# Splitting one late output store on the Pool queue into row ranges, with a new readiness rule for stores

A Trainium2 kernel in Tile, reviewed for correctness before it was run.

## The reference

~~~python
import numpy as np
def setup_inputs():
    batch, heads, seq, dim = 8, 12, 512, 64
    depth = int(np.log2(seq))
    return {
        "Q": np.random.randn(batch, heads, seq, dim).astype(np.float32),
        "K": np.random.randn(batch, heads, seq, dim).astype(np.float32),
        "V": np.random.randn(batch, heads, seq, dim).astype(np.float32),
    }
def reference(Q: np.ndarray, K: np.ndarray, V: np.ndarray) -> np.ndarray:
    batch, heads, seq, dim = Q.shape
    scale = 1.0 / np.sqrt(dim)
    mask = np.zeros((seq, seq))
    for i in range(seq):
        mask[i, i] = 1
        parent = i
        while parent > 0:
            parent = (parent - 1) // 2
            mask[i, parent] = 1
    scores = np.einsum('bhqd,bhkd->bhqk', Q, K) * scale
    scores = scores + (1 - mask) * (-1e9)
    weights = np.exp(scores - np.max(scores, axis=-1, keepdims=True))
    weights = weights / (np.sum(weights, axis=-1, keepdims=True) + 1e-10)
    return np.einsum('bhqk,bhkd->bhqd', weights, V).astype(np.float32)
import numpy as _np_drawn
_drawn = setup_inputs
def setup_inputs():
    _np_drawn.random.seed(105976188)
    return _drawn()
~~~

## The kernel before

This version passed the check below.

~~~python
from contextlib import ExitStack
import numpy as np
import ml_dtypes
import concourse.bass as bass
import concourse.tile as tile
from concourse import bass_utils, mybir
from concourse._compat import with_exitstack
CODE = 2048.0
CODE_ROWS = 40
NOUT = 11
BEHIND = 56
UNITS = (
    ("A", 0), ("B", 0), ("L", 3), ("L", 1), ("A", 3), ("B", 3),
    ("T", 0), ("T", 3), ("T", 2), ("T", 1),
    ("A", 2), ("B", 2), ("L", 0), ("L", 2), ("A", 1), ("B", 1),
)
ROWS = {"T": 0, "L": 32, "A": 64, "B": 96}
WUNITS = (
    ("A", 3), ("B", 3), ("L", 1), ("L", 3), ("A", 0), ("B", 0),
    ("T", 1), ("T", 3), ("T", 0), ("T", 2),
    ("A", 2), ("B", 2), ("L", 0), ("L", 2), ("A", 1), ("B", 1),
)
MIXED = {1: 0, 3: 1, 0: 2, 2: 3}
LEAVES = {3: 0, 0: 1, 2: 2, 1: 3}
TOP = 6
TILE2 = (0, 12, 10, 2)
WTILE2 = (2, 12, 10, 0)
SELF = (2, 3, 2, 3)
ORDER = (2, 0, 3, 1)
PLACE = (1, 3, 0, 2)
VTILE = ((0, 0), (1, 0), (2, 0), (1, 1), (2, 1))
WVTILE = ((0, 0), (1, 0), (1, 1), (2, 0), (2, 1))
def _psum_unit(u):
    return 9 * (u % 2) + u // 2
def _slot_layout(t):
    found = sorted((_psum_unit(u), ROWS[kind]) for u, (kind, s) in enumerate(UNITS) if s == t)
    return [r for _, r in found], [u for u, _ in found]
def _rows(kind, parity):
    if parity and kind in "AB":
        return 64 + "AB".index(kind) + 2 * np.arange(32)
    return ROWS[kind] + np.arange(32)
def _nodes(u0, units=UNITS, parity=False):
    return np.concatenate([4 * _rows(kind, parity) + t for kind, t in units[u0:u0 + 4]])
def _path(n):
    return [1.0 if c == "1" else -1.0 for c in bin(n + 1)[3:]]
def _mask_codes():
    k1 = np.zeros((64, 128), np.float32)
    q1 = np.zeros((64, 4, 128), np.float32)
    k2 = np.zeros((64, 128), np.float32)
    q2 = np.zeros((64, 4, 128), np.float32)
    k1w = np.zeros((64, 128), np.float32)
    k2w = np.zeros((64, 128), np.float32)
    def key(codes, row, bits, col, node):
        path = _path(node)
        assert len(path) <= bits
        codes[row:row + len(path), col] = np.array(path) * CODE
        codes[row + bits, col] = -len(path) * CODE
    def query(codes, row, bits, col, node):
        path = _path(node)[:bits]
        codes[(slice(row, row + len(path)),) + col] = path
        codes[(row + bits,) + col] = 1.0
    for c, node in enumerate(_nodes(TOP)):
        key(k1, 0, 7, c, node)
    for c, node in enumerate(_nodes(TOP, WUNITS)):
        key(k1w, 0, 7, c, node)
    for t in range(4):
        for c, node in enumerate(_nodes(TILE2[t])):
            key(k2, 10 * t, 9, c, node)
        for c, node in enumerate(_nodes(WTILE2[t], WUNITS, True)):
            key(k2w, 10 * t, 9, c, node)
        for p in range(128):
            node = 4 * p + t
            query(q1, 0, 7, (PLACE[t], p), node)
            if p >= 32:
                query(q2, 10 * (SELF[t] if p < 64 else t), 9, (PLACE[t], p), node)
    return np.concatenate([k1, q1.reshape(64, -1), k2, q2.reshape(64, -1), k1w, k2w], axis=1)
EYE = ((0, 1, 2), (2, 3, 2), (6, -2, -1), (0, 3, 2), (1, 2, 1))
def _eye_twice():
    return np.concatenate([np.eye(128, dtype=np.float32)] * 2, axis=1)
@with_exitstack
def kernel_body(
    ctx: ExitStack,
    tc: tile.TileContext,
    Q: bass.AP,
    K: bass.AP,
    V: bass.AP,
    out: bass.AP,
):
    nc = tc.nc
    B, H, S, D = Q.shape
    P = nc.NUM_PARTITIONS
    assert S == 512 and D == 64 and P == 128 and (B * H) % 4 == 0
    scale = float(1.0 / np.sqrt(D))
    NH = B * H
    NQ = NH // 4
    NP = 2 * NQ
    WIDE = 8
    KB, VB, VO = 8, 16, 8
    assert NH % VB == 0
    fp32 = mybir.dt.float32
    bf16 = mybir.dt.bfloat16
    int32 = mybir.dt.int32
    AF = mybir.ActivationFunctionType
    ALU = mybir.AluOpType
    Qr = Q.rearrange("b h (p t) d -> p (b h) (t d)", t=4)
    Kr = K.rearrange("b h (p t) d -> p (b h) (t d)", t=4)
    Qw, Kw = [
        x.rearrange("b (h2 hp) (r s) d -> (hp r) (b h2) (s d)", hp=2, s=8) for x in (Q, K)
    ]
    Vr = V.rearrange("b h (p t) d -> p (b h) (t d)", t=4)
    Or = out.rearrange("b h (p t) d -> p (b h) (t d)", t=4)
    perm_dram = nc.inline_tensor(_eye_twice().astype(ml_dtypes.bfloat16), name="tree_eye")
    code_dram = nc.inline_tensor(
        _mask_codes()[0:CODE_ROWS].astype(ml_dtypes.bfloat16), name="tree_codes"
    )
    ctx.enter_context(tc.manual_schedule())
    consts = ctx.enter_context(tc.tile_pool(name="consts", bufs=1))
    loads = ctx.enter_context(tc.tile_pool(name="loads", bufs=4))
    vloads = ctx.enter_context(tc.tile_pool(name="vloads", bufs=3))
    work = ctx.enter_context(tc.tile_pool(name="work", bufs=4))
    etpool = ctx.enter_context(tc.tile_pool(name="etpool", bufs=3))
    small = ctx.enter_context(tc.tile_pool(name="small", bufs=4))
    opool = ctx.enter_context(tc.tile_pool(name="opool", bufs=NOUT))
    psS = ctx.enter_context(tc.tile_pool(name="psS", bufs=1, space=bass.MemoryType.PSUM))
    psT = ctx.enter_context(tc.tile_pool(name="psT", bufs=1, space=bass.MemoryType.PSUM))
    psO = ctx.enter_context(tc.tile_pool(name="psO", bufs=1, space=bass.MemoryType.PSUM))
    ptile = consts.tile([P, 256], bf16)
    codes = consts.tile([P, 1536], bf16)
    first = {}
    for name, src in (("K", Kr), ("Q", Qr)):
        first[name] = consts.tile([P, 2, 4, D], fp32, name=f"first{name}")
    def first_load(eng, name, src):
        eng.dma_start(
            out=first[name][:, :, :, :].rearrange("p h t d -> p h (t d)"), in_=src[:, 0:2, :]
        )
    first_load(nc.sync, "K", Kr)
    nc.scalar.dma_start(out=ptile[:, :], in_=perm_dram.ap())
    first_load(nc.scalar, "Q", Qr)
    nc.sync.dma_start(out=codes[0:CODE_ROWS, :], in_=code_dram.ap())
    eye = ptile[:, 0:256]
    def eye_blocks(first, x, y):
        return bass.AP(
            eye.tensor, eye.offset + 32 * first,
            [list(eye.ap[0]), [32 * x, 2], [32 * y, 2], [1, 32]],
        )
    qperm, *perms = [eye_blocks(*e) for e in EYE]
    k1code = codes[:, 0:128]
    q1code = codes[:, 128:640]
    k2code = codes[:, 640:768]
    q2code = codes[:, 768:1280]
    k1wide = codes[:, 1280:1408]
    k2wide = codes[:, 1408:1536]
    idle = consts.tile([P, 512], bf16)
    nc.vector.memset(idle[:, :], 0.0)
    warm = small.tile([P, 1], fp32, name="warm")
    nc.vector.memset(warm[:, :], 0.0)
    nc.scalar.activation(out=warm[:, :], in_=warm[:, :], func=AF.Exp, scale=scale)
    nc.scalar.copy(out=codes[64:64 + CODE_ROWS, 0:1280], in_=codes[0:CODE_ROWS, 0:1280])
    NV = 2
    NE = 3
    vts, e2s = [], []
    for n in range(NE):
        e2_n = consts.tile([P, 2, 4, 128], bf16, name=f"e2_{n}")
        nc.vector.memset(e2_n[:, :, :, 0:32], 0.0)
        e2s.append(e2_n)
    for n in range(NV):
        vt_n = [
            consts.tile([P, VB, k, D + 2], bf16, name=f"vt{n}_{part}")
            for part, k in enumerate((1, 2, 2))
        ]
        for vt_part in vt_n:
            nc.vector.memset(vt_part[:, :, :, D:D + 1], 1.0)
        vts.append(vt_n)
    qsts, ksts, vsts = {}, {}, {}
    issued = {(name, h) for name in ("kst", "qst") for h in (0, 1)}
    qTs, kTs, kqs, obs, ets, ofs = {}, {}, {}, {}, {}, {}
    ktp = psT.tile([P, 32, 32], bf16, name="ktp")
    qtp = psT.tile([P, 32, 32], bf16, name="qtp")
    def load(kept, pool, name, size, src, h0, n):
        b = h0 // size
        issued.update((name, h) for h in range(h0, h0 + n))
        if b not in kept:
            kept[b] = pool.tile([P, size, 4, D], bf16, name=name)
        return nc.gpsimd.dma_start(
            out=kept[b][:, h0 % size:h0 % size + n, :, :].rearrange("p h t d -> p h (t d)"),
            in_=src[:, h0:h0 + n, :],
        )
    def load_qk(kept, name, narrow, wide, h0, n):
        if h0 < 2 * WIDE:
            return load(kept, loads, name, KB, narrow, h0, n)
        b = h0 // KB
        issued.update((name, h) for h in range(h0, h0 + n))
        if b not in kept:
            kept[b] = loads.tile([P, KB, 4, D], bf16, name=name)
        return nc.gpsimd.dma_start(
            out=kept[b][:, h0 % KB:h0 % KB + n, :, :].rearrange(
                "p (g x) t d -> p g (x t d)", x=2
            ),
            in_=wide[:, h0 // 2:(h0 + n) // 2, :],
        )
    def load_k(h0, n):
        return load_qk(ksts, "kst", Kr, Kw, h0, n)
    def load_q(h0, n):
        return load_qk(qsts, "qst", Qr, Qw, h0, n)
    def head(i, a):
        return 2 * i + a if i < WIDE else 4 * (i // 2) + i % 2 + 2 * a
    def load_v(h0, n):
        assert h0 + n <= VB
        issued.update((part, h) for part in ("upper", "even", "odd") for h in range(h0, h0 + n))
        return load(vsts, vloads, "vst", VB, Vr, h0, n)
    def load_rows(o, *names):
        if o not in vsts:
            vsts[o] = vloads.tile([P, VB, 4, D], bf16, name="vst")
        for name in names:
            p0, n, row, step = {"even": (0, 32, 64, 2), "odd": (32, 32, 65, 2), "upper": (64, 64, 0, 1)}[name]
            issued.update((name, h) for h in range(VB * o, VB * o + VB))
            nc.gpsimd.dma_start(
                out=vsts[o][p0:p0 + n, :, :, :].rearrange("p h t d -> p h (t d)"),
                in_=Vr[row:row + step * (n - 1) + 1:step, VB * o:VB * o + VB, :],
            )
    def needs(part, o, h0, h1, *names):
        assert all((name, VB * o + h) in issued for name in names for h in range(h0, h1)), (part, o)
        issued.update(("vt", part, VB * o + h) for h in range(h0, h1))
    def stepped(src, step):
        return bass.AP(
            src.tensor, src.offset, [list(src.ap[0]), list(src.ap[1]), [step * D, 2], [1, D]]
        )
    def spread(copy, o, part, h0, h1):
        vt, vst = vts[o % NV], vsts[o]
        if o:
            h = slice(h0, h1)
            if part in range(6, 10):
                needs(part, o, h0, h1, "upper")
                j = part - 6
                src = vst[64:96, h, WUNITS[TOP + j][1], :]
                dst = vt[0][32 * j:32 * j + 32, h, 0, 0:D]
            elif part == "M":
                needs(part, o, h0, h1, "upper", "even", "odd")
                src, dst = vst[:, h, 2:4, :], vt[2][:, h, :, 0:D]
            elif part == "X":
                assert all(("vt", "M", VB * o + k) in issued for k in range(h0, h1))
                needs(part, o, h0, h1, "upper")
                src, dst = vst[96:128, h, 0:2, :], vt[2][64:96, h, :, 0:D]
            elif part == "Y":
                needs(part, o, h0, h1, "even", "odd")
                src, dst = vst[0:64, h, 0:2, :], vt[1][64:128, h, :, 0:D]
            else:
                needs(part, o, h0, h1, "upper")
                q, slot = {"Z0": (0, 1), "Z1": (32, 3)}[part]
                src = stepped(vst[96:128, h, slot, :], -1)
                dst = vt[1][q:q + 32, h, :, 0:D]
        elif part < 4:
            needs(part, o, h0, h1, "upper")
            pair, slot, step = ((2, 0, 3), (2, 2, -1), (1, 3, -3), (1, 1, 1))[part]
            src = stepped(vst[32:64, h0:h1, slot, :], step)
            dst = vt[pair][32 * part:32 * part + 32, h0:h1, :, 0:D]
        elif part < 6:
            needs(part, o, h0, h1, "even", "odd")
            r = part - 4
            src = vst[64:128, h0:h1, r:3 + r:2, :]
            dst = vt[1 + r][64 * r:64 * r + 64, h0:h1, :, 0:D]
        else:
            needs(part, o, h0, h1, "upper")
            j = part - 6
            src = vst[0:32, h0:h1, UNITS[TOP + j][1], :]
            dst = vt[0][32 * j:32 * j + 32, h0:h1, 0, 0:D]
        if copy != nc.vector.tensor_copy:
            dst, src = dst.bitcast(int32), src.bitcast(int32)
        return copy(out=dst, in_=src)
    PARTS = ((0, 1, 2, 3, 4, 5, 6, 7, 8, 9), ("M", "X", "Y", "Z0", "Z1", 6, 7, 8, 9))
    def spread_top(o, h0=0, h1=VB):
        for part in range(6, 10):
            spread(nc.gpsimd.tensor_copy, o, part, h0, h1)
    def spread_pool(*pieces):
        for piece in pieces:
            spread(nc.gpsimd.tensor_copy, *piece)
    q1wide, q2wide = [q.rearrange("p (c u) -> p u c", u=2) for q in (q1code, q2code)]
    def transpose_one(dst, i, a, t, units, st, perm):
        step = units[1] - units[0]
        if units[2] - units[1] == step:
            dst = dst[64 * a:64 * a + 64, units[0]:units[3] + 1:step, :]
        else:
            gap = units[2] - units[0]
            dst = dst[64 * a:64 * a + 64, units[0]:units[0] + 2 * gap, :].rearrange(
                "p (x y) c -> p x y c", x=2
            )[:, :, 0:2, :]
        h = head(i, a)
        nc.tensor.transpose(out=dst, in_=st[h // KB][:, h % KB, t, :], identity=perm)
    def narrow_copy(i, k, src):
        src = bass.AP(src.tensor, src.offset, [list(src.ap[0]), [32, 8], [9 * 32, 2], [1, 32]])
        nc.vector.tensor_copy(
            out=kqs[i][:, k, 0:16, :].rearrange("p (x y) c -> p x y c", y=2), in_=src
        )
    def narrow_k(i):
        for t in range(4):
            for a in range(2):
                transpose_one(ktp, i, a, t, _slot_layout(t)[1], ksts, perms[t])
        kqs[i] = kq = work.tile([P, 2, 20, 32], bf16, name="kq")
        kTs[i] = kq[:, 0, 0:16, :]
        qTs[i] = kq[:, 1, 0:16, :].rearrange("p (t u) c -> p t (u c)", t=4)
        narrow_copy(i, 0, ktp)
    def narrow_q(i):
        for x, t in enumerate(ORDER):
            for a in range(2):
                transpose_one(
                    qtp, i, a, t, [2 * x, 2 * x + 1, 2 * x + 9, 2 * x + 10], qsts, qperm,
                )
        narrow_copy(i, 1, qtp)
    def columns(src, first, *dims):
        src = src[:, first:first + 1]
        return bass.AP(src.tensor, src.offset, [list(src.ap[0])] + [list(d) for d in dims])
    def slots(st, i):
        return st[2 * i // KB].rearrange("p (g x) t d -> p g (x t) d", x=2)
    def wide_k(i):
        kp = ktp.rearrange("p u c -> p (u c)")
        st = slots(ksts, i)
        for u in range(2):
            for t in range(4):
                mixed = 64 * MIXED[t] + 32 * u
                leaves = 512 + 64 * LEAVES[t] + 32 * u
                for a in range(2):
                    nc.tensor.transpose(
                        out=columns(
                            kp[64 * a:64 * a + 64, :], mixed, (256, 2), (leaves - mixed, 2), (1, 32)
                        ),
                        in_=st[:, 2 * i % KB // 2 + a, 4 * u + t, :],
                        identity=ptile[:, 0:128],
                    )
        kk = work.tile([P, 2, 20, 32], bf16, name="kq")
        flat = kk.rearrange("p b u c -> p (b u c)")
        for b in range(2):
            kTs[i + b] = kk[:, b, :, :]
        nc.vector.tensor_copy(
            out=columns(flat, 32 * TOP, (640, 2), (32, 4), (2, 16), (1, 2)),
            in_=columns(kp, 0, (256, 2), (64, 4), (1, 16), (32, 2)),
        )
        nc.vector.tensor_copy(
            out=columns(flat, 64, (320, 4), (32, 2), (2, 16), (1, 2)),
            in_=columns(kp, 16, (128, 4), (64, 2), (1, 16), (32, 2)),
        )
        nc.vector.tensor_copy(
            out=columns(flat, 0, (320, 4), (128, 2), (1, 64)),
            in_=columns(kp, 512, (128, 4), (64, 2), (1, 64)),
        )
    def wide_q(i):
        qp = qtp.rearrange("p u c -> p (u c)")
        halves = qp.rearrange("p (b c) -> p b c", b=2)
        st = slots(qsts, i)
        for u in range(2):
            for x, t in enumerate(ORDER):
                c = 256 * u + 64 * x
                for a in range(2):
                    nc.tensor.transpose(
                        out=halves[64 * a:64 * a + 64, :, c:c + 64],
                        in_=st[:, 2 * i % KB // 2 + a, 4 * u + t, :],
                        identity=ptile[:, 0:128],
                    )
        qq = work.tile([P, 2, 20, 32], bf16, name="kq")
        for b in range(2):
            qTs[i + b] = qq[:, b, 0:16, :].rearrange("p (t u) c -> p t (u c)", t=4)
        nc.vector.tensor_copy(
            out=qq[:, :, 0:16, :].rearrange("p b u c -> p b (u c)"), in_=halves
        )
    def turn(name, i):
        heads = [head(i + b, a) for b in range(2 if i >= WIDE else 1) for a in range(2)]
        assert all((name, h) in issued for h in heads), (name, i)
        {"kst": (narrow_k, wide_k), "qst": (narrow_q, wide_q)}[name][i >= WIDE](i)
        return i + (2 if i >= WIDE else 1)
    def keys(i, a, u):
        return kTs[i][64 * a:64 * a + 64, u:u + 4, :].rearrange("p u c -> p (u c)")
    def scores1(i):
        sp = psS.tile([P, 2, 512], fp32, name="s1")
        for a in range(2):
            nc.tensor.matmul(
                out=sp[:, a, :],
                lhsT=(k1code if i < WIDE else k1wide)[64 * a:64 * a + CODE_ROWS, :],
                rhs=(q1code[64 * a:64 * a + CODE_ROWS, :] if i < WIDE
                     else q1wide[64 * a:64 * a + CODE_ROWS, :, :]),
                start=True, stop=False,
            )
        for a in range(2):
            nc.tensor.matmul(
                out=sp[:, a, :], lhsT=keys(i, a, TOP),
                rhs=qTs[i][64 * a:64 * a + 64, :, :].rearrange("p t c -> p (t c)"),
                start=False, stop=True,
            )
        et = etpool.tile([P, 2, 4, 128], bf16, name="e1")
        nc.scalar.activation(
            out=et[:, :, :, :].rearrange("p a t c -> p (a t c)"),
            in_=sp[:, :, :].rearrange("p a c -> p (a c)"),
            func=AF.Exp, scale=scale,
        ) if i < WIDE else nc.scalar.activation(
            out=et[:, :, :, :].rearrange("p a t (r u) -> p a (t r) u", u=2),
            in_=sp[:, :, :].rearrange("p a (u c) -> p a c u", u=2),
            func=AF.Exp, scale=scale,
        )
        ets[i] = et
    def scores2_wide(i):
        sp = psS.tile([P, 2, 4, 128], fp32, name="s2")
        flat = sp[:, :, :, :].rearrange("p a t c -> p a (t c)").rearrange(
            "p a (u c) -> p a u c", u=2
        )
        qT = qTs[i].rearrange("p t c -> p (t c)").rearrange("p (u c) -> p u c", u=2)
        for a in range(2):
            nc.tensor.matmul(
                out=flat[:, a, :, :].rearrange("p u (t c) -> p u t c", t=4)[:, :, :, 16:64],
                lhsT=k2wide[64 * a:64 * a + CODE_ROWS, :],
                rhs=q2wide[64 * a:64 * a + CODE_ROWS, :, :].rearrange(
                    "p u (t c) -> p u t c", t=4
                )[:, :, :, 16:64],
                start=True, stop=False,
            )
        for t, lo, hi in ((2, 16, 96), (0, 96, 128), (3, 144, 224), (1, 224, 256)):
            for a in range(2):
                nc.tensor.matmul(
                    out=flat[:, a, :, lo:hi], lhsT=keys(i, a, WTILE2[t]),
                    rhs=qT[64 * a:64 * a + 64, :, lo:hi], start=False, stop=t == 1,
                    skip_group_check=t in (2, 3),
                )
        for a in range(2):
            nc.scalar.activation(
                out=e2s[i % NE][:, a, :, 32:128].rearrange("p t (r u) -> p t r u", u=2),
                in_=flat[:, a, :, :].rearrange("p u (t r) -> p t r u", t=4)[:, :, 16:64, :],
                func=AF.Exp, scale=scale,
            )
    def scores2(i):
        if i >= WIDE:
            return scores2_wide(i)
        sp = psS.tile([P, 2, 4, 128], fp32, name="s2")
        flat = sp[:, :, :, :].rearrange("p a t c -> p a (t c)")
        for a in range(2):
            nc.tensor.matmul(
                out=sp[:, a, :, 32:128], lhsT=k2code[64 * a:64 * a + CODE_ROWS, :],
                rhs=q2code[64 * a:64 * a + CODE_ROWS, :].rearrange(
                    "p (t c) -> p t c", t=4
                )[:, :, 32:128],
                start=True, stop=False,
            )
        for t, lo, hi in ((2, 32, 192), (0, 192, 256), (3, 288, 448), (1, 448, 512)):
            for a in range(2):
                nc.tensor.matmul(
                    out=flat[:, a, lo:hi], lhsT=keys(i, a, TILE2[t]),
                    rhs=qTs[i][64 * a:64 * a + 64, :, :].rearrange("p t c -> p (t c)")[:, lo:hi],
                    start=False, stop=t == 1, skip_group_check=t in (2, 3),
                )
        nc.scalar.activation(
            out=e2s[i % NE][:, :, :, 32:128].rearrange("p a t c -> p (a t) c"),
            in_=sp[:, :, :, 32:128].rearrange("p a t c -> p (a t) c"),
            func=AF.Exp, scale=scale,
        )
    def values(i):
        if i < NP - 1:
            obs[i] = ob = psO.tile([P, 2, 512], fp32, name="ob")
        else:
            obs[i] = ob = psS.tile([P, 2, 512], fp32, name="s1")
        e1, e2, vt = ets[i], e2s[i % NE], vts[(head(i, 0) // VB) % NV]
        vtile = VTILE if i < WIDE else WVTILE
        assert all(("vt", n, head(i, a)) in issued for n in PARTS[i >= WIDE] for a in range(2))
        def product(e, a, t, tile_v, lo=0, hi=128, **flags):
            nc.tensor.matmul(
                out=ob[lo:hi, a, 65 * t:65 * t + 65],
                lhsT=e[:, a, PLACE[t], lo:hi],
                rhs=vt[vtile[tile_v][0]][:, head(i, a) % VB, vtile[tile_v][1], 0:D + 1],
                **flags,
            )
        def halves(a):
            for t in (0, 1):
                product(e2, a, t, 1 + SELF[t], 0, 64, start=False, stop=t == 1)
                product(e2, a, t, 1 + t, 64, 128, start=False, stop=t == 1)
        for a in range(2):
            for t in range(4):
                product(e1, a, t, 0, start=t == 0, stop=False)
            for t in (2, 3):
                product(e2, a, t, 1 + t, start=False, stop=False)
            if i == NP - 1:
                halves(a)
        if i < NP - 1:
            for a in range(2):
                halves(a)
    def norm(i):
        g = head(i, 0) // VO
        if g not in ofs:
            ofs[g] = opool.tile([P, VO, 4, D], fp32, name="of")
        o4 = obs[i][:, :, 0:260].rearrange("p a (t c) -> p a t c", c=D + 1)
        rec = small.tile([P, 2, 4, 1], fp32, name="rec")
        for a, n in ((0, 2),) if i < NP - 1 else ((0, 1), (1, 1)):
            nc.vector.reciprocal(out=rec[:, a:a + n, :, :], in_=o4[:, a:a + n, :, D:D + 1])
            first, last, step = head(i, a) % VO, head(i, a + n - 1) % VO, head(i, 1) - head(i, 0)
            nc.vector.tensor_tensor(
                out=ofs[g][:, first:last + 1:step, :, :],
                in0=o4[:, a:a + n, :, 0:D],
                in1=rec[:, a:a + n, :, :].to_broadcast([P, n, 4, D]),
                op=ALU.mult,
            )
    def store(eng, h0, n, step=1, p0=0, p1=P):
        g, f = divmod(h0, VO)
        return eng.dma_start(
            out=Or[p0:p1, h0:h0 + step * (n - 1) + 1:step, :],
            in_=ofs[g][p0:p1, f:f + step * (n - 1) + 1:step, :, :].rearrange(
                "p h t d -> p h (t d)"
            ),
        )
    APART, APART_AT, APART_ROWS = 76, 41, (0, 64, 91, 116, P)
    def store_apart():
        for p0, p1 in zip(APART_ROWS, APART_ROWS[1:]):
            store(nc.sync, APART, 4, 1, p0, p1)
    def pool_program():
        ops = [
            (load_k, 2, 2), (load_q, 2, 2), (load_v, 0, 4), (load_v, 4, 4),
            (load_k, 4, 2), (load_k, 6, 2), (load_q, 4, 2), (load_k, 8, 4),
            (load_q, 6, 2), (load_q, 8, 4), (load_v, 8, 8), (load_k, 12, 4),
            (load_q, 12, 4), (load_k, 16, 4), (load_rows, 1, "upper"),
            (load_q, 16, 4), (load_rows, 1, "even"), (load_k, 20, 4), (load_rows, 1, "odd"),
            (load_q, 20, 4), (load_k, 24, 8), (load_q, 24, 4), (load_rows, 2, "upper"),
            (load_q, 28, 4), (load_k, 32, 4), (load_rows, 2, "even", "odd"),
            (load_q, 32, 8), (load_k, 36, 4), (load_rows, 3, "upper"),
            (spread_pool, (1, "Z0", 8, 16), (1, "Z1", 8, 16)),
            (load_k, 40, 8), (load_q, 40, 8), (load_rows, 3, "even", "odd"),
            (spread_top, 2, 0, 16), (spread_pool, (2, "Z0", 0, 16), (2, "Z1", 0, 16)),
            (load_q, 48, 4), (spread_pool, (2, "X", 0, 8)),
            (load_k, 48, 8), (spread_pool, (2, "X", 8, 16)),
            (load_q, 52, 4), (load_rows, 4, "upper"), (spread_top, 3, 0, 16),
            (load_k, 56, 8), (load_q, 56, 8), (load_rows, 4, "even", "odd"),
            (spread_pool, (3, "X", 0, 8), (3, "Z0", 0, 16), (3, "Z1", 0, 16), (3, "X", 8, 16)),
            (load_rows, 5, "upper"), (store, nc.gpsimd, 0, VO),
        ]
        loaded, stored = 88, 1
        for h in range(64, NH, KB):
            top = [(spread_top, h // VB + 0)] if h % VB == 8 and 4 <= h // VB + 0 < NH // VB else []
            ops += [(load_k, h, KB)] + top + [(load_q, h, KB)]
            while loaded < min(h + 32, NH):
                names = ("even", "odd") if loaded % VB else ("upper",)
                ops.append((load_rows, loaded // VB) + names)
                loaded += KB
            if top:
                o = h // VB
                ops.append((spread_pool, (o, "X", 0, 16), (o, "Z0", 0, 16), (o, "Z1", 0, 16)))
            while VO * stored + VO + BEHIND <= h + KB:
                ops.append((store, nc.gpsimd, VO * stored, VO))
                stored += 1
        for g in range(stored, NH // VO - 1):
            ops.append((store, nc.gpsimd, VO * g, APART - VO * g if g == APART // VO else VO))
        return ops
    def ready(op, i):
        f, args = op[0], op[1:]
        if f in (load_k, load_q):
            return 2 * (i + 3) >= args[0] + args[1] - 4 * KB
        if f is load_v:
            return True
        if f is load_rows:
            return 2 * i >= VB * (args[0] - 2)
        if f is spread_pool:
            tops = [(("vt", "M", VB * o + h) in issued) for o, part, h0, h1 in args if part == "X"
                    for h in range(h0, h1)]
            return 2 * i >= VB * (args[0][0] + 1 - NV) and all(tops)
        if f is spread_top:
            return 2 * i >= VB * (args[0] + 1 - NV)
        return 2 * i >= args[1] + args[2]
    BY_VECTOR = {
        0: [(0, 2, 0, 8), (0, 7, 0, 4), (0, 1, 0, 8), (0, 6, 0, 8), (0, 3, 0, 8), (0, 9, 0, 8)],
        1: [(0, 0, 4, 8)],
        2: [(0, 7, 4, 16), (0, 4, 8, 12)],
        3: [(0, 5, 8, 16), (0, 2, 8, 16), (0, 3, 8, 16)],
        4: [(0, 0, 8, 16)],
        5: [(0, 9, 12, 16)],
        6: [(0, 4, 12, 16)],
        7: [(1, "M", 0, 8), (1, "Y", 0, 8), (1, 7, 0, 8)],
        8: [(1, "X", 0, 8), (1, 8, 0, 8), (1, 9, 0, 8)],
        9: [(1, "M", 8, 16)],
        10: [(1, "Y", 8, 16), (1, 7, 8, 16)],
        11: [(1, "X", 8, 16), (1, 8, 8, 16)],
        12: [(2, "M", 0, 8)],
        14: [(2, "M", 8, 16)],
        15: [(2, "Y", 0, 8)],
        16: [(2, "Y", 8, 16)],
        18: [(3, "M", 0, 8)],
        20: [(3, "M", 8, 16)],
        22: [(3, "Y", 0, 8)],
        24: [(3, "Y", 8, 16)],
    }
    BY_SCALAR = {
        0: [(0, 8, 0, 8), (0, 5, 0, 8), (0, 0, 0, 4), (0, 4, 0, 8)],
        3: [(0, 8, 8, 16), (0, 6, 8, 16)],
        4: [(0, 9, 8, 12), (0, 1, 8, 16)],
        6: [(1, 6, 0, 8)],
        7: [(1, "Z0", 0, 8)],
        8: [(1, "Z1", 0, 8)],
        9: [(1, 6, 8, 16)],
        12: [(1, 9, 8, 16)],
    }
    STEADY_VECTOR = {0: [("M", 0, 8)], 2: [("M", 8, 16)], 4: [("Y", 0, 8)], 6: [("Y", 8, 16)]}
    def spread_by(copy, table, steady, i):
        o, j = divmod(i, 8)
        todo = table.get(i, [])
        if 4 <= o + 1 < NH // VB:
            todo = todo + [(o + 1,) + piece for piece in steady.get(j, [])]
        for args in todo:
            spread(copy, *args)
    program = pool_program()
    def pool(i):
        while program and ready(program[0], i):
            op = program.pop(0)
            op[0](*op[1:])
    def spin(name, n):
        pool, shape = (psS, [P, 2, 512]) if name == "s1" else (psO, [P, 2, 512])
        tile = pool.tile(shape, fp32, name=name)
        for _ in range(n):
            nc.tensor.matmul(
                out=tile[:, 0, :], lhsT=idle[:, 0:128], rhs=idle[:, :], start=True, stop=True
            )
    spin("s1", 9)
    for kept, name, src in ((ksts, "kst", "K"), (qsts, "qst", "Q")):
        kept[0] = loads.tile([P, KB, 4, D], bf16, name=name)
        nc.vector.tensor_copy(out=kept[0][:, 0:2, :, :], in_=first[src][:, :, :, :])
    FIRST = ['KSQ', 'SXKQXDVAKQ', 'SVKQ', 'SKQAV', 'KSVXQA', 'SAKQVDW', 'SKDVQ', 'SVD', 'SVDKQX']
    pool(-1)
    kdone, qdone = turn("kst", 0), turn("qst", 0)
    valued = False
    for i in range(NP + 1):
        steps = FIRST[i] if i < len(FIRST) else "SVK" if i % 2 else "SVQ"
        for step in steps:
            if step == "S" and i < NP:
                scores1(i)
                scores2(i)
            if step == "V" and i >= 1:
                values(i - 1)
                norm(i - 1)
                valued = True
            if step == "K" and kdone < NP:
                kdone = turn("kst", kdone)
            if step == "Q" and qdone < NP:
                qdone = turn("qst", qdone)
            if step == "W":
                nc.scalar.copy(
                    out=codes[64:64 + CODE_ROWS, 1280:1536], in_=codes[0:CODE_ROWS, 1280:1536]
                )
            if step == "X":
                spin("s1" if valued else "ob", 2)
            if step == "D":
                spread_by(nc.vector.tensor_copy, BY_VECTOR, STEADY_VECTOR, i)
            if step == "A":
                spread_by(nc.scalar.copy, BY_SCALAR, {}, i)
        if "D" not in steps:
            spread_by(nc.vector.tensor_copy, BY_VECTOR, STEADY_VECTOR, i)
        if "A" not in steps:
            spread_by(nc.scalar.copy, BY_SCALAR, {}, i)
        pool(i)
        if i == APART_AT:
            store_apart()
        if i >= NP - 3 and i < NP:
            store(nc.sync, head(i - 1, 0), 2, 2)
    assert not program
    store(nc.sync, head(NP - 1, 0), 1)
    store(nc.scalar, head(NP - 1, 1), 1)
_INS = ['Q', 'K', 'V']
_OUTS = [((8, 12, 512, 64), 'float32')]
def kernel(**inputs):
    import numpy as _np
    import concourse.bacc as _bacc
    import concourse.tile as _tile
    from concourse import mybir as _mybir
    from concourse.bass_utils import run_bass_kernel_spmd as _run
    nc = _bacc.Bacc("TRN2", target_bir_lowering=False, num_devices=1)
    arrays, args = {}, []
    for name in _INS:
        a = _np.ascontiguousarray(inputs[name])
        if a.dtype.kind in "iu":
            a = a.astype(_np.int64)
        arrays[f"in_{name}_dram"] = a
        args.append(nc.dram_tensor(f"in_{name}_dram", a.shape, _mybir.dt.from_np(a.dtype), kind="ExternalInput").ap())
    for i, (shape, dtype) in enumerate(_OUTS):
        dt = _mybir.dt.from_np(_np.dtype(dtype))
        args.append(nc.dram_tensor(f"out_{i}_dram", shape, dt, kind="ExternalOutput").ap())
    with _tile.TileContext(nc) as tc:
        kernel_body(tc, *args)
    r = _run(nc, [arrays], core_ids=[0])
    got = tuple(r.results[0][f"out_{i}_dram"] for i in range(len(_OUTS)))
    return got[0]
~~~

## The change

The store of heads 72 to 75 used to be one Pool-queue DMA. It becomes six DMAs for heads 72 and 73, cut by the partition bounds in `SPLIT_ROWS`, and one DMA for heads 74 and 75, so that the late output traffic goes out in smaller pieces. A store may now end in the middle of a group of four heads, so `ready` rounds the end head up to a multiple of four, because the wide path finishes heads in interleaved groups of four.

~~~diff
--- before.py
+++ after.py
@@ -500,8 +500,9 @@
                 "p h t d -> p h (t d)"
             ),
         )
     APART, APART_AT, APART_ROWS = 76, 41, (0, 64, 91, 116, P)
+    SPLIT_ROWS = (0, 25, 27, 61, 67, 84, P)
     def store_apart():
         for p0, p1 in zip(APART_ROWS, APART_ROWS[1:]):
             store(nc.sync, APART, 4, 1, p0, p1)
     def pool_program():
@@ -538,9 +539,14 @@
             while VO * stored + VO + BEHIND <= h + KB:
                 ops.append((store, nc.gpsimd, VO * stored, VO))
                 stored += 1
         for g in range(stored, NH // VO - 1):
-            ops.append((store, nc.gpsimd, VO * g, APART - VO * g if g == APART // VO else VO))
+            if g == APART // VO:
+                for p0, p1 in zip(SPLIT_ROWS, SPLIT_ROWS[1:]):
+                    ops.append((store, nc.gpsimd, VO * g, 2, 1, p0, p1))
+                ops.append((store, nc.gpsimd, VO * g + 2, APART - VO * g - 2))
+            else:
+                ops.append((store, nc.gpsimd, VO * g, VO))
         return ops
     def ready(op, i):
         f, args = op[0], op[1:]
         if f in (load_k, load_q):
@@ -554,9 +560,9 @@
                     for h in range(h0, h1)]
             return 2 * i >= VB * (args[0][0] + 1 - NV) and all(tops)
         if f is spread_top:
             return 2 * i >= VB * (args[0] + 1 - NV)
-        return 2 * i >= args[1] + args[2]
+        return 2 * i >= -(-(args[1] + args[2]) // 4) * 4
     BY_VECTOR = {
         0: [(0, 2, 0, 8), (0, 7, 0, 4), (0, 1, 0, 8), (0, 6, 0, 8), (0, 3, 0, 8), (0, 9, 0, 8)],
         1: [(0, 0, 4, 8)],
         2: [(0, 7, 4, 16), (0, 4, 8, 12)],
~~~

## The check

The check is the build for the chip, then a run in the instruction-level simulator with its race detector on. The run must end, and the outputs must be finite and agree with the reference within bounds. The ways it can end:

A. it passes
B. a data race: two accesses to the same memory (SBUF, PSUM or DRAM) that nothing orders, a PSUM bank conflict among them
C. a semaphore race: a wait that different increments can meet, or an increment or clear that is not ordered with a wait and can change what the wait sees
D. deadlock or hang: instructions wait on each other for ever, whether the build finds the cycle, the simulator stops, or the run times out
E. NaN or inf turns up in an output or on the way
F. wrong values: finite, but they differ from the reference by more than the check allows
G. a read of memory that was never written or still holds another tile's data, or an access out of bounds
H. the build refuses the kernel: no space, an operand or instruction that the hardware rules do not allow, or a check of the builder such as low-precision accumulation
I. the chip stops the program with an error

## The review, before the run

**Scope.** Only the new constant `SPLIT_ROWS`, the tail of `pool_program` and the last line of `ready` change. The matmuls, PSUM tiles, Exp calls and spreads are emitted as before, and numerics are untouched.

**Which ops change.** `stored` starts at 1. The loop over h = 64, 72, 80, 88 adds one store each time, leaving `stored` at 5. The last loop then runs g = 5 to 10. Only g = 9 equals `APART // VO`, so VO * g = 72. It yields six ops `(store, nc.gpsimd, 72, 2, 1, p0, p1)` and one op `(store, nc.gpsimd, 74, 2)`.

**Coverage of the output.** `SPLIT_ROWS` is increasing from 0 to 128, so its ranges tile the partitions with no gap or overlap.
- Heads 72 and 73 come from the six pieces, and 74 and 75 from the seventh store.
- Heads 76 to 79 still come from `store_apart`, and 80 to 87 from g = 10.
- Heads 88 to 95 come from the sync stores at i = 45, 46 and 47 and the two final stores.

Every head is written once.

**Arguments.** `op[0](*op[1:])` calls `store(nc.gpsimd, 72, 2, 1, p0, p1)`, which matches `store(eng, h0, n, step=1, p0=0, p1=P)`. `divmod(72, 8)` gives g = 9, f = 0, so the source is `ofs[9][p0:p1, 0:2]`. For h0 = 74, f = 2. Source and destination shapes agree.

**Readiness, the place that deserves the least trust.** In the wide path `head(i, a)` is `4 * (i // 2) + i % 2 + 2 * a`. Pair 36 writes heads 72 and 74; pair 37 writes 73 and 75. `pool(i)` runs after `norm(i - 1)`.
- Under the old rule a store ending at 74 would be released at i = 37. Only `norm(36)` has been emitted by then, so head 73 would be read unwritten.
- The new expression parses as 4 * ceil(x / 4). It turns 74 into 76, which needs i >= 38. `norm(37)` has been emitted by then.
- All other store ends are multiples of four, so their release trips do not move.

**Order between DVE and DMA.** The pieces are traced after both writers of heads 72 and 73, so Tile sees the read-after-write on `ofs[9]` and makes the DMAs wait. Later writes to `ofs[9]`, from `norm(38)` and `norm(39)`, touch heads 4 to 7 of the tile, disjoint from the slices being stored.

**Slot reuse.** Twelve groups share `NOUT` = 11 buffers. Group 11 reuses the slot of group 0, whose single store is unchanged. Nothing reuses the slot of `ofs[9]`.

**DRAM writes.** Within each head the pieces are disjoint contiguous runs, though the pieces interleave across the two heads. `store_apart` already has this pattern over four heads, as unordered DMAs.

**DMA legality.** Odd partition starts are new on the Pool queue, but `APART_ROWS` already uses 91 and 116 on the sync queue. A plain DMA copy, as here, has no quadrant rule for its start partition. Each run is 256 fp32 elements, 1 KiB, and the descriptor total for these heads does not grow materially. The Trainium skill page "DMA: Bandwidth & Descriptors" says the number of engines used follows from the dim sizes, while a software-generated DMA still posts all 16 increments. Counts such as 17 or 2 cost speed only.

**Semaphores.** Tile assigns the DMA semaphores. Seven stores in a row at `pool(38)` is a shorter burst than the load burst at `pool(-1)`, which already passes.

**Hang.** All Pool loads and spreads precede these stores in `program`. For their data the stores wait only on earlier DVE work. The g = 10 store needs i >= 44, within the loop's last trip of 48, so `assert not program` holds.

Chances: A 94%, B 1.5%, C 1%, D 0.5%, E 0.2%, F 0.8%, G 1%, H 0.8%, I 0.2%.
Forecast: A

## The result

The version passed the check. It also gave the right result on a Trainium2 chip.

## An earlier try

An earlier version of this change read memory that it had not written, or went out of bounds:

~~~text
RuntimeError: Attempt to read data for sbuf tensor of_2730 (id: 174) accessed memory that's partially uninitialized
~~~

From that version to this one:

~~~diff
--- before.py
+++ after.py
@@ -561,7 +561,7 @@
             return 2 * i >= VB * (args[0][0] + 1 - NV) and all(tops)
         if f is spread_top:
             return 2 * i >= VB * (args[0] + 1 - NV)
-        return 2 * i >= args[1] + args[2]
+        return 2 * i >= -(-(args[1] + args[2]) // 4) * 4
     BY_VECTOR = {
         0: [(0, 2, 0, 8), (0, 7, 0, 4), (0, 1, 0, 8), (0, 6, 0, 8), (0, 3, 0, 8), (0, 9, 0, 8)],
         1: [(0, 0, 4, 8)],
~~~

## Which parts matter

Each of these was run through the same check:

- the change without its part at lines 542 to 542 (from `ops.append((store, nc.gpsimd, VO * g, APART - VO * g if g == APART // `) of the kernel before: passed the check
- the change without its part at lines 558 to 558 (from `return 2 * i >= args[1] + args[2]`) of the kernel before: read memory that it had not written, or went out of bounds ("RuntimeError: Attempt to read data for sbuf tensor of_2730 (id: 174) accessed memory that's partially uninitialized")

## Why

**The release rule is what keeps the reads right.** The six pieces carry `VO * g, 2` with `VO * g` equal to 72, so `args[1] + args[2]` is 74. Under the old `return 2 * i >= args[1] + args[2]` they are released at trip 37. The new line rounds 74 up to 76, so they are released at trip 38.

**Why one trip matters.** In the wide path `head` gives `4 * (i // 2) + i % 2 + 2 * a`. Pair 36 holds heads 72 and 74, and pair 37 holds 73 and 75. A trip i runs `norm(i - 1)` before `pool(i)`. At `pool(37)` only `norm(36)` has been traced, so head 72 is in `ofs[9]` and head 73 is not. At `pool(38)` `norm(37)` has been traced as well.

**Why the old rule is not a race.** Tile orders accesses by the order in which they are traced. A store traced at trip 37 comes before the write of head 73, so Tile makes that write wait for the store. The store reads bytes that nothing has written yet, and in a defined order. Group 9 is the tenth group in `opool`, which has `NOUT` = 11 buffers, so its slot had no earlier tile if slots are taken in rotation. The message, too, calls the memory partially uninitialized.

**What the runs decide.** The earlier try differs only in that line. It stopped with "accessed memory that's partially uninitialized" on a tile named `of_2730`. The run without the part at line 558 is the same program and failed with the same message. The six pieces are the only stores passed through `ready` whose end is not a multiple of four, so only their release moves between the two rules. The failing tile is therefore `ofs[9]` by elimination. The message does not say which of the six pieces was read first.

**The queue does reach the pieces at trip 37 under the old rule.** `program` is strictly in order. The last pieces ahead that wait on the spreads need part `M` of group 5, which `STEADY_VECTOR` emits at trips 32 and 34. The g = 8 store ends at 72 and goes at trip 36. Nothing is left in front at trip 37.

**The split is harmless under the new rule.** The run without the part at line 542 keeps the single four-head store and passed. That store ends at 76, so its release trip is 38 under either rule. The full version, with the split, passed too.

**Coverage.** `SPLIT_ROWS = (0, 25, 27, 61, 67, 84, P)` rises from 0 to 128 without gap or overlap, for heads 72 and 73. The line `ops.append((store, nc.gpsimd, VO * g + 2, APART - VO * g - 2))` gives heads 74 and 75. A bound left out at either end would leave output rows unwritten (not run).

**Later writers of the same tile.** `norm(38)` and `norm(39)` write heads 76 to 79, which are indices 4 to 7 of `ofs[9]`. The seven Pool stores read indices 0 to 3. Twelve groups share 11 buffers, so in rotation the one `opool` slot reused is that of group 0, by group 11.

**What the evidence does not settle.** No timing is shown, so whether the split or the chosen bounds help is open. No run tried another store, released through `ready`, that ends in the middle of a group.

## On a chip

The version gave the right result on a Trainium2 chip, so correctness there rests on that stated result. Speed is open: nothing shown times the seven smaller stores against the single one, and the Trainium skill page "DMA: Bandwidth & Descriptors" says that every DMA carries a fixed cost of about 2 µs and that small transfers are mostly overhead.

## The review in hindsight

The forecast of A was right, and the deciding step was the count under "Readiness". It set pair 36 at heads 72 and 74 and pair 37 at 73 and 75. It then said that under the old rule "Only `norm(36)` has been emitted by then, so head 73 would be read unwritten." The earlier try and the run without the part at line 558 both failed in that way.

The step also checked that the new expression turns 74 into 76 and that the other store ends do not move. That showed the rule to be sufficient here without disturbing the other stores.

One small gap is that "Seven stores in a row at `pool(38)`" assumes that nothing earlier in `program` is still holding the queue. The review did not count the trips of those earlier entries. They do clear by trip 36, and a later release would still have come after `norm(37)`.

## What to carry to other kernels

When a transfer is split into smaller ones, recompute the release condition of each piece from the units that its producer finishes together. A condition based on the bare end index needs checking wherever the producer does not fill indices in order; here the heads were interleaved in groups of four, and an end of 74 released a read one trip before head 73 was written. A framework that orders accesses by trace order does not repair a read traced before its writer, so count which producer call has been traced when the consumer is emitted.
